# A change to a kernel

A Trainium2 kernel in Tile. Each change is traced through the code before it is run; then its result is given, and at the end why.

## The inputs

From the reference program:

~~~python
D_MODEL = 1024
BATCH = 1
SEQ = 1024
DEPTH = 2
DEC_BATCH = 8
DEC_SEQ = 8
PAST_LEN = 8192
PAGE_SIZE = 128
EPS = 1e-6
N_EVEN = (DEPTH + 1) // 2
N_ODD = DEPTH // 2
D_POOL = D_MODEL // 2
POOL_WINDOWS = (2, 4, 8, 16)
POOL_GROUPS = len(POOL_WINDOWS)
POOL_GC = D_POOL // POOL_GROUPS
POOL_PREV = max(POOL_WINDOWS) - 1
D_CONV = D_MODEL // 2
CONV_W = 3
D_AB_IN = D_POOL + 3 * D_CONV
D_SGU = D_MODEL
SGU_HEADS = 8
SGU_HD = D_SGU // SGU_HEADS
CHUNK = 128
D_FF = 4 * D_MODEL
kernel_name = "hybrid_pool_conv_sgu_decoder_step"
_drawn_inputs = setup_inputs
def setup_inputs(seed: int = 0) -> dict:
    key = jax.random.key(seed)
    ks = jax.random.split(key, 24)
    nrm = lambda k, shape, sc: jax.random.normal(k, shape, jnp.float32) * sc
    gain = lambda k, shape: 1.0 + 0.05 * jax.random.normal(k, shape, jnp.float32)
    return {
        "x_prompt": nrm(ks[0], (BATCH, SEQ, D_MODEL), 1.0),
        "x_sample": nrm(ks[1], (DEC_BATCH, DEC_SEQ, D_MODEL), 1.0),
        "state_pool": nrm(ks[2], (N_EVEN, DEC_BATCH, POOL_PREV, D_POOL), 1.0),
        "state_conv": nrm(ks[3], (N_EVEN, DEC_BATCH, CONV_W - 1, D_CONV), 1.0),
        "g_mix_pre": gain(ks[4], (DEPTH, D_MODEL)),
        "g_mix_post": gain(ks[5], (DEPTH, D_MODEL)),
        "g_ffn_pre": gain(ks[6], (DEPTH, D_MODEL)),
        "g_ffn_post": gain(ks[7], (DEPTH, D_MODEL)),
        "w_in_ab": nrm(ks[8], (N_EVEN, D_MODEL, D_AB_IN), D_MODEL ** -0.5),
        "w_pool_grp": nrm(ks[9], (N_EVEN, POOL_GROUPS, POOL_GC, POOL_GC), POOL_GC ** -0.5),
        "pool_scale": gain(ks[10], (N_EVEN, D_POOL)),
        "conv_w": nrm(ks[11], (N_EVEN, CONV_W, D_CONV), CONV_W ** -0.5),
        "w_out_ab": nrm(ks[12], (N_EVEN, D_POOL + D_CONV, D_MODEL), (D_POOL + D_CONV) ** -0.5),
        "w_uv": nrm(ks[13], (N_ODD, D_MODEL, 2 * D_SGU), D_MODEL ** -0.5),
        "g_v": gain(ks[14], (N_ODD, D_SGU)),
        "w_spatial": nrm(ks[15], (N_ODD, SGU_HEADS, CHUNK, CHUNK), CHUNK ** -0.5),
        "b_spatial": gain(ks[16], (N_ODD, SGU_HEADS, CHUNK)),
        "w_out_c": nrm(ks[17], (N_ODD, D_SGU, D_MODEL), D_SGU ** -0.5),
        "w_up": nrm(ks[18], (DEPTH, D_MODEL, D_FF), D_MODEL ** -0.5),
        "w_down": nrm(ks[19], (DEPTH, D_FF, D_MODEL), D_FF ** -0.5),
    }
def setup_inputs(seed=0):
    import zlib
    import numpy as np
    out = dict(_drawn_inputs(seed))
    spreads = {}
    factors = {}
    for name, (base, spread) in spreads.items():
        noise = np.random.default_rng([zlib.crc32(name.encode()), seed]).standard_normal(out[name].shape)
        drawn = base * np.exp(spread * noise) if base else spread * noise
        out[name] = __import__('jax').numpy.asarray(drawn.astype(out[name].dtype))
    for name, factor in factors.items():
        out[name] = (out[name] * factor).astype(out[name].dtype)
    return out
~~~

## The kernel

This version passes the check below.

~~~python
from collections import deque
from contextlib import ExitStack
import concourse.bass as bass
import concourse.tile as tile
from concourse import mybir
from concourse.masks import make_identity
from concourse._compat import with_exitstack
F32 = mybir.dt.float32
F32R = mybir.dt.float32r
AF = mybir.ActivationFunctionType
ALU = mybir.AluOpType
AX = mybir.AxisListType
P = 128
D = 1024
KT = D // P
EPS = 1e-6
CH = [(0, 384), (384, 384), (768, 320)]
NC = len(CH)
PROMPT2 = 256
NSLOT = 8
E_STEPS = 1
U_STEPS = 7
F_STEPS = 3
WINDOWS = (2, 4, 8, 16)
G_MIX_PRE, G_MIX_POST, G_FFN_PRE, G_FFN_POST, G_V, G_PS, G_CW = 0, 16, 32, 48, 64, 72, 76
class Weights:
    def __init__(self, nc, raw_pool, w_pool):
        self.nc, self.raw_pool, self.w_pool = nc, raw_pool, w_pool
        self.src, self.tiles, self.plan = [], {}, deque()
        self.started = 0
    def add(self, shape, views):
        ids = []
        for v in views:
            ids.append(len(self.src))
            self.src.append((shape, v))
        return ids
    def col(self, w, c0):
        v = w.rearrange("(k p) n -> p k n", p=P)[:, :, c0:c0 + P]
        self.plan.append((4, self.add((4, P), [v[:, 0:4], v[:, 4:8]])))
    def rows(self, w, starts):
        vs = [w[r:r + P, :].rearrange("p (k n) -> p k n", k=KT) for r in starts]
        lo = self.add((4, P), [v[:, 0:4] for v in vs])
        hi = self.add((4, P), [v[:, 4:8] for v in vs])
        for p in zip(lo, hi):
            self.plan.append((4, list(p)))
    def blk(self, w, k0, c0):
        v = w.rearrange("(k p) n -> p k n", p=P)[:, k0:k0 + 4, c0:c0 + 256]
        self.plan.append((2, self.add((2, 256), [v[:, 0:2], v[:, 2:4]])))
    def take(self, k):
        return [self.plan.popleft() for _ in range(k)]
    def prep(self):
        if self.started == len(self.src):
            return
        nc, i = self.nc, self.started
        self.started += 1
        (a, b), v = self.src[i]
        wt = self.w_pool.tile([P, 2, a, b], F32R, name="w", tag="w")
        self.tiles[i] = wt
        raw = self.raw_pool.tile([P, a, b], F32, name="raw", tag="raw")
        nc.sync.dma_start(out=raw, in_=v)
        nc.scalar.copy(out=wt[:, 0], in_=raw)
        nc.vector.tensor_tensor(out=wt[:, 1], in0=raw, in1=wt[:, 0].bitcast(F32), op=ALU.subtract)
    def get(self, piece, k):
        per, ids = piece
        t = self.tiles[ids[k // per]]
        return t[:, 0, k % per, :], t[:, 1, k % per, :]
    def done(self, piece, half=None):
        for s in (0, 1) if half is None else (half,):
            del self.tiles[piece[1][s]]
            self.prep()
@with_exitstack
def decoder_step(ctx: ExitStack, tc: tile.TileContext, I, O):
    nc = tc.nc
    (y_prompt, y_sample, npool_p, npool_s, nconv_p, nconv_s, nv_s) = O
    const = ctx.enter_context(tc.tile_pool(name="const", bufs=1))
    h_pool = ctx.enter_context(tc.tile_pool(name="h", bufs=1))
    a_pool = ctx.enter_context(tc.tile_pool(name="acc", bufs=1))
    x_pool = ctx.enter_context(tc.tile_pool(name="x", bufs=1))
    f_pool = ctx.enter_context(tc.tile_pool(name="f", bufs=3))
    w_pool = ctx.enter_context(tc.tile_pool(name="w", bufs=NSLOT))
    raw_pool = ctx.enter_context(tc.tile_pool(name="raw", bufs=3))
    rb_pool = ctx.enter_context(tc.tile_pool(name="rb", bufs=1))
    mix_pool = ctx.enter_context(tc.tile_pool(name="mix", bufs=1))
    bh_pool = ctx.enter_context(tc.tile_pool(name="bh", bufs=3))
    tmp_pool = ctx.enter_context(tc.tile_pool(name="tmp", bufs=5))
    sm = ctx.enter_context(tc.tile_pool(name="sm", bufs=2))
    ps_pool = ctx.enter_context(tc.tile_pool(name="ps", bufs=6, space=bass.MemoryType.PSUM))
    aux_pool = ctx.enter_context(tc.tile_pool(name="aux", bufs=2, space=bass.MemoryType.PSUM))
    dram = ctx.enter_context(tc.tile_pool(name="dram", bufs=1, space=bass.MemoryType.DRAM))
    W = Weights(nc, raw_pool, w_pool)
    def psum():
        return ps_pool.tile([P, 512], F32, name="ps", tag="ps")
    def aux():
        return aux_pool.tile([P, 512], F32, name="aux", tag="aux")
    def tmp():
        return tmp_pool.tile([P, 384], F32, name="tmp", tag="tmp")
    def fslot(c, dtype=F32R):
        return f_pool.tile([P, 2, CH[c][1]], dtype, name=f"f{c}", tag=f"f{c}")
    bg = deque()
    def pump(k):
        while k > 0 and bg:
            try:
                next(bg[0])
                k -= 1
            except StopIteration:
                bg.popleft()
    def drain():
        while bg:
            pump(1)
    ident = const.tile([P, P], F32, name="ident")
    make_identity(nc, ident)
    fold = const.tile([P, P], F32, name="fold")
    nc.vector.memset(fold, 0.0)
    for a in range(-3, 4):
        nc.gpsimd.affine_select(out=fold, in_=fold, pattern=[[-1, P]], compare_op=ALU.not_equal,
                                fill=1.0 / D, base=32 * a, channel_multiplier=1)
    eps_t = const.tile([P, 1], F32, name="eps_t")
    nc.vector.memset(eps_t, EPS)
    rc = const.tile([P, 4, 16], F32, name="rc")
    for i, w in enumerate(WINDOWS):
        nc.vector.memset(rc[:, i, :], 1.0 / w)
        for t in range(w - 1):
            nc.vector.memset(rc[:, i, t:t + 1], 1.0 / (t + 1))
    stage = [a_pool.tile([P, 3 if c < 2 else 2, D], F32, name=f"st{c}", tag=f"acc{c}") for c in range(NC)]
    stage_s = h_pool.tile([P, D], F32, name="st_s", tag="hl2")
    def staged(c, j):
        return stage_s[0:64] if (c, j) == (2, 2) else stage[c][:, j]
    def load_tokens(c, js=(0, 1, 2)):
        for j in js:
            r = CH[c][0] + j * P
            src = I["x_sample"].rearrange("b t d -> (b t) d") if (c, j) == (2, 2) else I["x_prompt"][0, r:r + P, :]
            nc.sync.dma_start(out=staged(c, j), in_=src)
    warm = const.tile([P, 1], F32, name="warm")
    nc.scalar.activation(out=warm, in_=eps_t, func=AF.Sqrt)
    load_tokens(0, [0])
    gin = tmp_pool.tile([P, P], F32, name="gin", tag="tmp")
    for q, (nm, o, r, v) in enumerate((
        ("g_mix_pre", G_MIX_PRE, 16, "l (k p) -> (l k) p"),
        ("g_mix_post", G_MIX_POST, 16, "l (k p) -> (l k) p"),
        ("g_ffn_pre", G_FFN_PRE, 16, "l (k p) -> (l k) p"),
        ("g_ffn_post", G_FFN_POST, 16, "l (k p) -> (l k) p"),
        ("g_v", G_V, 8, "l (k p) -> (l k) p"),
        ("pool_scale", G_PS, 4, "l (k p) -> (l k) p"),
        ("conv_w", G_CW, 12, "l w (k p) -> (l w k) p"),
    )):
        nc.sync.dma_start(out=gin[o:o + r, :], in_=I[nm].rearrange(v, p=P))
        if q in (2, 5):
            load_tokens(0, [1 + q // 3])
    gp = aux()
    nc.tensor.transpose(gp[:, 0:88], gin[0:88, :], ident[0:88, 0:88])
    gains = const.tile([P, 88], F32, name="gains")
    nc.vector.tensor_copy(out=gains, in_=gp[:, 0:88])
    def gcol(j):
        return gains[:, j:j + 1]
    w_in, w_out = I["w_in_ab"][0], I["w_out_ab"][0]
    U_, X_, B_, C_ = 0, 512, 1024, 1536
    for i in range(4):
        for o in (C_, X_, U_) if i == 0 else (U_, C_, X_):
            W.col(w_in, o + i * P)
        if 0 < i < 3:
            W.rows(w_out, [(i - 1) * P, 512 + (i - 1) * P])
        W.col(w_in, B_ + i * P)
    W.rows(w_out, [2 * P, 512 + 2 * P, 3 * P, 512 + 3 * P])
    FFN_PLAN = [("U", [0, 1, 2, 3]), ("D", [0, 1]), ("U", [4]), ("D", [2, 3])]
    for b in range(2, 14):
        FFN_PLAN += [("U", [2 * b + 1, 2 * b + 2]), ("D", [2 * b, 2 * b + 1])]
    FFN_PLAN += [("U", [29, 30, 31]), ("E", [28, 29, 30, 31])]
    SGU_PLAN = [("U", [0, 1, 2]), ("D", [0, 1]), ("U", [3, 4]), ("D", [2, 3]), ("U", [5, 6, 7]), ("E", [4, 5, 6, 7])]
    def list_plan(plan, wu, wd):
        for kind, ts_ in plan:
            if kind == "U":
                for j in ts_:
                    W.col(wu, j * P)
            else:
                W.rows(wd, [j * P for j in ts_])
    list_plan(FFN_PLAN, I["w_up"][0], I["w_down"][0])
    for cb in range(4):
        for kh in range(2):
            W.blk(I["w_uv"][0], kh * 4, D + cb * 256)
    list_plan(SGU_PLAN, I["w_uv"][0], I["w_out_c"][0])
    list_plan(FFN_PLAN, I["w_up"][1], I["w_down"][1])
    take = W.take
    for _ in range(3):
        W.prep()
    load_tokens(1)
    for _ in range(NSLOT - 3):
        W.prep()
    load_tokens(2)
    def mm3(out, terms):
        last = len(terms) - 1
        for j, (lh, ll, rh, rl) in enumerate(terms):
            nc.tensor.matmul(out, lhsT=lh, rhs=rh, start=(j == 0), stop=False)
            nc.tensor.matmul(out, lhsT=lh, rhs=rl, start=False, stop=False)
            nc.tensor.matmul(out, lhsT=ll, rhs=rh, start=False, stop=(j == last))
    X, H, RB, ACC, VTOK = {}, {}, {}, {}, {}
    def up_unit(p, c):
        n = CH[c][1]
        h = H[c]
        ps = psum()
        mm3(ps[:, 0:n], [W.get(p, k) + (h[0][:, k, :], h[1][:, k, :]) for k in range(KT)])
        return ps[:, 0:n]
    def rsqrt_small(src, n):
        v = sm.tile([P, n], F32, name="v", tag="v")
        y = sm.tile([P, n], F32, name="y", tag="y")
        t = sm.tile([P, n], F32, name="t", tag="t")
        nc.scalar.activation(out=y, in_=src, func=AF.Sqrt, bias=eps_t)
        nc.vector.tensor_scalar(out=v, in0=src, scalar1=EPS, scalar2=None, op0=ALU.add)
        nc.vector.reciprocal(out=y, in_=y)
        nc.vector.tensor_tensor(out=t, in0=v, in1=y, op=ALU.mult)
        nc.vector.tensor_tensor(out=t, in0=t, in1=y, op=ALU.mult)
        nc.vector.tensor_scalar(out=t, in0=t, scalar1=-0.5, scalar2=1.5, op0=ALU.mult, op1=ALU.add)
        nc.vector.tensor_tensor(out=y, in0=t, in1=y, op=ALU.mult)
        return v, y
    def rstat(ss, n, out, vtok=None, rtok=None):
        nb = n // 32
        tr = tmp()
        nc.vector.transpose(out=tr[:, 0:n], in_=ss[:, 0:n])
        red = sm.tile([P, 12], F32, name="red", tag="red")
        nc.vector.reduce_sum(out=red[:, 0:nb], in_=tr[:, 0:n].rearrange("p (b f) -> p b f", f=32), axis=AX.X)
        yield
        ap = aux()
        nc.tensor.matmul(ap[:, 0:nb], lhsT=fold, rhs=red[:, 0:nb], start=True, stop=True)
        v, y = rsqrt_small(ap[:, 0:nb], nb)
        yield
        if out is not None:
            nc.vector.transpose(out=out, in_=y.unsqueeze(2).broadcast_to([P, nb, 32]))
        for dst, src, last in ((vtok, v, 192), (rtok, y, 256)):
            if dst is None:
                continue
            for a in range(4):
                q = slice(32 * a, 32 * a + 32)
                if nb == 12:
                    nc.vector.tensor_copy(out=dst[q, 0:3], in_=src[q, a:12:4])
                else:
                    nc.vector.tensor_copy(out=dst[q, 0:2], in_=src[q, a:8:4])
                    b = last // 32 + a
                    if b < nb:
                        nc.vector.tensor_copy(out=dst[q, 2:3], in_=src[q, b:b + 1])
        yield
    def sq_add(m, src, ss, n):
        if m == 0:
            nc.scalar.activation(out=ss[:, 0:n], in_=src, func=AF.Square)
        else:
            t = tmp()
            nc.scalar.activation(out=t[:, 0:n], in_=src, func=AF.Square)
            nc.gpsimd.tensor_tensor(out=ss[:, 0:n], in0=ss[:, 0:n], in1=t[:, 0:n], op=ALU.add)
    def pre_tile(c, m, g, ss, src=None):
        n, x, h = CH[c][1], X[c][:, m, :], H[c]
        v = x if src is None else src
        nc.scalar.activation(out=h[0][:, m, :], in_=v, func=AF.Copy, scale=gcol(g + m))
        nc.vector.scalar_tensor_tensor(out=h[1][:, m, :], in0=v, scalar=gcol(g + m),
                                       in1=h[0][:, m, :].bitcast(F32), op0=ALU.mult, op1=ALU.subtract)
        if src is not None:
            (nc.scalar.copy if m % 2 else nc.vector.tensor_copy)(out=x, in_=src)
        if ss is not None:
            sq_add(m, x, ss, n)
    xd = [dram.tile([P, KT * n], F32, name=f"xd{c}") for c, (off, n) in enumerate(CH)]
    def pre_end(c, ss, spill, vtok):
        n = CH[c][1]
        if spill:
            nc.scalar.dma_start(out=xd[c], in_=X[c].rearrange("p k n -> p (k n)"))
        RB[c] = rb_pool.tile([P, n], F32, name=f"rb{c}", tag=f"rb{c}")
        if vtok:
            VTOK[c] = const.tile([P, 3], F32, name=f"vtok{c}", tag=f"vt{c}")
        yield from rstat(ss, n, RB[c], VTOK[c] if vtok else None)
    def new_h(c):
        shape = [P, KT, CH[c][1]]
        H[c] = (h_pool.tile(shape, F32R, name=f"hh{c}", tag=f"hh{c}"), h_pool.tile(shape, F32R, name=f"hl{c}", tag=f"hl{c}"))
    def reload_x(c):
        n = CH[c][1]
        X[c] = x_pool.tile([P, KT, n], F32, name=f"x{c}", tag=f"x{c}")
        nc.sync.dma_start(out=X[c].rearrange("p k n -> p (k n)"), in_=xd[c])
    def boundary(c, ss1, gpost, gpre, spill, vtok):
        n, x, acc = CH[c][1], X[c], ACC[c]
        rt = fslot(c, F32)
        rb1, ss2 = rt[:, 0, :], rt[:, 1, :]
        yield from rstat(ss1, n, rb1)
        new_h(c)
        def scale(m):
            eng = nc.gpsimd if m % 2 else nc.vector
            eng.tensor_tensor(out=acc[:, m, :], in0=acc[:, m, :], in1=rb1, op=ALU.mult)
        scale(1)
        scale(0)
        for m in range(KT):
            if m % 2 == 0 and m + 3 < KT:
                scale(m + 3)
            if m % 2 == 1 and m + 1 < KT:
                scale(m + 1)
            nc.vector.scalar_tensor_tensor(out=x[:, m, :], in0=acc[:, m, :], scalar=gcol(gpost + m),
                                           in1=x[:, m, :], op0=ALU.mult, op1=ALU.add)
            pre_tile(c, m, gpre, ss2)
            yield
        yield from pre_end(c, ss2, spill, vtok)
    OT = {}
    def out_tiles(c):
        n, x = CH[c][1], X[c]
        ot = h_pool.tile([P, 3 if c < 2 else 2, D], F32, name=f"ot{c}", tag=f"hl{c}")
        OT[c] = [ot[:, j] for j in range(3 if c < 2 else 2)]
        if c == 2:
            OT[c].append(w_pool.tile([P, D], F32, name="ot_s", tag="w")[0:64])
        for j, o in enumerate(OT[c]):
            r = o.shape[0]
            for g in range(2):
                ps = psum()
                for q in range(4):
                    nc.tensor.transpose(ps[0:r, q * P:(q + 1) * P], x[:, g * 4 + q, j * P:j * P + r], ident)
                nc.scalar.copy(out=o[:, g * 512:(g + 1) * 512], in_=ps[0:r, :])
                yield
    def final(c, ss1, gpost):
        off, n = CH[c]
        acc = ACC[c]
        for m in range(KT):
            nc.scalar.activation(out=acc[:, m, :], in_=acc[:, m, :], func=AF.Copy, scale=gcol(gpost + m))
            yield
        rtok = const.tile([P, 3], F32, name=f"rtok{c}", tag=f"vt{c}")
        yield from rstat(ss1, n, None, None, rtok)
        for j, o in enumerate(OT[c]):
            r = o.shape[0]
            for g in range(2):
                ps = psum()
                for q in range(4):
                    nc.tensor.transpose(ps[0:r, q * P:(q + 1) * P], acc[:, g * 4 + q, j * P:j * P + r], ident)
                oh = o[:, g * 512:(g + 1) * 512]
                nc.vector.scalar_tensor_tensor(out=oh, in0=ps[0:r, :], scalar=rtok[0:r, j:j + 1], in1=oh,
                                               op0=ALU.mult, op1=ALU.add)
                cols = slice(g * 512, (g + 1) * 512)
                if r == P:
                    dst = y_prompt[0, off + j * P:off + (j + 1) * P, cols]
                else:
                    dst = y_sample.rearrange("b t d -> (b t) d")[:, cols]
                nc.sync.dma_start(out=dst, in_=oh)
                yield
    def down_unit(c, ws, fs, first, ss1=None, steps=0):
        n, acc = CH[c][1], ACC[c]
        for m in range(KT):
            ps = psum()
            mm3(ps[:, 0:n], [W.get(p, m) + (f[:, 0, :], f[:, 1, :]) for p, f in zip(ws, fs)])
            if first:
                nc.scalar.copy(out=acc[:, m, :], in_=ps[:, 0:n])
            else:
                nc.vector.tensor_tensor(out=acc[:, m, :], in0=ps[:, 0:n], in1=acc[:, m, :], op=ALU.add)
            if ss1 is not None:
                sq_add(m, acc[:, m, :], ss1, n)
            if c == NC - 1 and m % 4 == 3:
                for p in ws:
                    W.done(p, m // 4)
            pump(steps)
    def split_f(c, src, f=None):
        f = fslot(c) if f is None else f
        nc.scalar.copy(out=f[:, 0, :], in_=src)
        nc.vector.tensor_tensor(out=f[:, 1, :], in0=src, in1=f[:, 0, :].bitcast(F32), op=ALU.subtract)
        return f
    def spare(c, where):
        shape = [P, 2, CH[c][1]]
        if where == "h":
            return h_pool.tile(shape, F32R, name=f"fh{c}", tag=f"hh{c}")
        if c < 2:
            return a_pool.tile(shape, F32R, name=f"fa{c}", tag=f"acc{c + 1}")
        return mix_pool.tile(shape, F32R, name="fm", tag="mixa")
    def new_acc(c):
        ACC[c] = a_pool.tile([P, KT, CH[c][1]], F32, name=f"acc{c}", tag=f"acc{c}")
    def last_block(ws, fs, gpost, gpre, spill=False, vtok=False):
        for c in range(NC):
            ss1 = tmp()
            down_unit(c, ws, [f[c] for f in fs], False, ss1, E_STEPS if gpre is not None else F_STEPS)
            bg.append(boundary(c, ss1, gpost, gpre, spill, vtok) if gpre is not None else final(c, ss1, gpost))
    def up_down(plan, evac, lead_in, gpost, gpre, spill, vtok, before_last=None):
        fs = {}
        for q, (kind, js) in enumerate(plan):
            ws = take(len(js))
            if kind == "U":
                pairs = list(zip(js, ws))
                spared = plan[-2][1][-1]
                if q == 0 and lead_in:
                    order = [(j, w, c) for c in range(NC) for j, w in pairs]
                else:
                    order = [(j, w, c) for j, w in pairs for c in range(NC)]
                for j, w, c in order:
                    f = None
                    if q == 0 and lead_in:
                        if j == 0:
                            while len(bg) > NC - 1 - c:
                                pump(1)
                            f = spare(c, "acc")
                    if j == spared:
                        f = spare(c, "h")
                    fs.setdefault(j, {})[c] = evac(j, c, w, f)
                    if c == NC - 1:
                        W.done(w)
                    pump(U_STEPS)
                if q == 0:
                    drain()
            elif kind == "D":
                first = js[0] == 0
                for c in range(NC):
                    if first:
                        new_acc(c)
                    down_unit(c, ws, [fs[j][c] for j in js], first)
                for j in js:
                    fs.pop(j)
            else:
                if before_last:
                    before_last()
                if gpre is None:
                    for c in range(NC):
                        bg.append(out_tiles(c))
                last_block(ws, [fs.pop(j) for j in js], gpost, gpre, spill, vtok)
    def begin(c):
        off, n = CH[c]
        X[c] = x_pool.tile([P, KT, n], F32, name=f"x{c}", tag=f"x{c}")
        ss = tmp()
        direct = c == 0
        if direct:
            new_h(c)
        def turn(ps, j, m):
            v = staged(c, j)[:, m * P:(m + 1) * P]
            r = v.shape[0]
            nc.tensor.transpose(ps[:, j * P:j * P + r], v, ident[0:r, 0:r])
        if direct:
            pss = [psum() if m < 6 else aux() for m in range(KT)]
            for j in range(3):
                for m in range(KT):
                    turn(pss[m], j, m)
            for m in range(KT):
                pre_tile(c, m, G_MIX_PRE, None, pss[m][:, 0:n])
            for m in range(KT):
                sq_add(m, X[c][:, m, :], ss, n)
        else:
            for m in range(KT):
                ps = aux()
                for j in range(3):
                    turn(ps, j, m)
                (nc.scalar.copy if m % 2 else nc.vector.tensor_copy)(out=X[c][:, m, :], in_=ps[:, 0:n])
                yield
        if not direct:
            new_h(c)
            for m in range(KT):
                pre_tile(c, m, G_MIX_PRE, ss)
                yield
        yield from pre_end(c, ss, True, False)
    for c in range(NC):
        bg.append(begin(c))
    while len(bg) > 2:
        pump(1)
    grp_raw = raw_pool.tile([P, 4, P], F32, name="grp_raw", tag="raw")
    nc.sync.dma_start(out=grp_raw, in_=I["w_pool_grp"][0].rearrange("g c d -> c g d"))
    grp = mix_pool.tile([P, 2, 4, P], F32R, name="grp", tag="mixa")
    nc.scalar.copy(out=grp[:, 0], in_=grp_raw)
    nc.vector.tensor_tensor(out=grp[:, 1], in0=grp_raw, in1=grp[:, 0].bitcast(F32), op=ALU.subtract)
    nc.scalar.dma_start(out=npool_s[0, :, 0:7, :], in_=I["state_pool"][0, :, 8:15, :])
    work = {}
    WU, WSA, WSB, WGC, WZ, WT, WY = 0, 400, 800, 1200, 1584, 1970, 2354
    W2U, W2SA, W2SB, W2GC, W2Z, W2T, W2Y = 0, 336, 672, 1008, 1328, 1650, 1970
    W2S = 2290
    class Work:
        def __init__(self, c):
            n = CH[c][1]
            t = x_pool.tile([P, 3072], F32, name=f"work{c}", tag=f"x{c}")
            o = (WU, WSA, WSB, WGC, WZ, WT, WY) if c < 2 else (W2U, W2SA, W2SB, W2GC, W2Z, W2T, W2Y)
            sizes = (16 + n, 16 + n, 16 + n, n, 2 + n, n, n)
            self.u, self.sa, self.sb, self.gc, self.z, self.t, self.y = [
                t[:, a:a + s] for a, s in zip(o, sizes)]
            if c == 2:
                self.us = t[:, W2S:W2S + 184].rearrange("p (b r) -> p b r", b=8)
                self.ssa = t[:, W2S + 184:W2S + 368].rearrange("p (b r) -> p b r", b=8)
                self.ssb = t[:, W2S + 368:W2S + 552].rearrange("p (b r) -> p b r", b=8)
                self.zs = t[:, W2S + 552:W2S + 632].rearrange("p (b r) -> p b r", b=8)
                self.zl = t[:, W2S + 632:W2S + 664]
    tt, stt, ts = nc.vector.tensor_tensor, nc.vector.scalar_tensor_tensor, nc.vector.tensor_scalar
    def lead(c, i):
        return CH[c][1] if c < 2 else PROMPT2
    def do_gc(i, c, p):
        wk = work[c]
        ps = up_unit(p, c)
        tt(out=wk.gc, in0=ps, in1=RB[c], op=ALU.mult)
    def do_xb(i, c, p):
        wk = work[c]
        n, nl = CH[c][1], lead(c, i)
        ps = up_unit(p, c)
        tt(out=wk.t, in0=ps, in1=RB[c], op=ALU.mult)
        tt(out=wk.z[:, 2:2 + n], in0=wk.t, in1=wk.gc, op=ALU.mult)
        if c == 0:
            nc.vector.memset(wk.z[:, 0:2], 0.0)
        else:
            nc.vector.tensor_copy(out=wk.z[:, 0:2], in_=work[c - 1].z[:, 384:386])
        cw = [gcol(G_CW + 4 * q + i) for q in range(3)]
        def conv(dst, z, s):
            ts(out=dst, in0=z(0), scalar1=cw[0], scalar2=None, op0=ALU.mult)
            stt(out=dst, in0=z(1), scalar=cw[1], in1=dst, op0=ALU.mult, op1=ALU.add)
            stt(out=dst, in0=z(2), scalar=cw[2], in1=dst, op0=ALU.mult, op1=ALU.add)
        if c == 2:
            zn = wk.z[:, 2 + nl:2 + n].rearrange("p (b r) -> p b r", b=8)
            sc = bh_pool.tile([P, P], F32, name="sc", tag="bh")
            nc.sync.dma_start(out=sc[0:16, :], in_=I["state_conv"][0, :, :, i * P:(i + 1) * P])
            ap = aux()
            nc.tensor.transpose(ap[:, 0:16], sc[0:16, :], ident[0:16, 0:16])
            nc.vector.tensor_copy(out=wk.zs[:, :, 0:2], in_=ap[:, 0:16].rearrange("p (b r) -> p b r", b=8))
            nc.vector.tensor_copy(out=wk.zs[:, :, 2:10], in_=zn)
            nc.vector.memset(wk.zl, 0.0)
            nc.vector.tensor_copy(out=wk.zl[:, 0:2], in_=wk.z[:, nl:nl + 2])
            nc.vector.tensor_copy(out=wk.zl[:, 2:18].rearrange("p (b r) -> p b r", b=8), in_=wk.zs[:, :, 8:10])
        conv(wk.t[:, 0:nl], lambda q: wk.z[:, q:q + nl], nl)
        if c == 2:
            conv(wk.t[:, nl:n].rearrange("p (b r) -> p b r", b=8), lambda q: wk.zs[:, :, q:q + 8], 64)
            ap = aux()
            nc.tensor.transpose(ap[0:32, 0:P], wk.zl, ident)
            zo = tmp()
            nc.vector.tensor_copy(out=zo[0:32, 0:P], in_=ap[0:32, 0:P])
            nc.scalar.dma_start(out=nconv_p[0, 0, :, i * P:(i + 1) * P], in_=zo[0:2, 0:P])
            nc.scalar.dma_start(out=nconv_s[0, :, :, i * P:(i + 1) * P], in_=zo[2:18, 0:P])
    def do_u(i, c, p):
        wk = work[c]
        n, nl, w = CH[c][1], lead(c, i), WINDOWS[i]
        ps = up_unit(p, c)
        tt(out=wk.u[:, 16:16 + n], in0=ps, in1=RB[c], op=ALU.mult)
        if c == 0:
            nc.vector.memset(wk.u[:, 0:16], 0.0)
        else:
            nc.vector.tensor_copy(out=wk.u[:, 0:16], in_=work[c - 1].u[:, 384:400])
        if c == 2:
            sp = bh_pool.tile([P, P], F32, name="sp", tag="bh")
            nc.sync.dma_start(out=sp[0:120, :],
                              in_=I["state_pool"].rearrange("a b r d -> (a b r) d")[:, i * P:(i + 1) * P])
            ap = aux()
            nc.tensor.transpose(ap[:, 0:120], sp[0:120, :], ident[0:120, 0:120])
            nc.vector.tensor_copy(out=wk.us[:, :, 0:15], in_=ap[:, 0:120].rearrange("p (b r) -> p b r", b=8))
            nc.vector.tensor_copy(out=wk.us[:, :, 15:23],
                                  in_=wk.u[:, 16 + nl:16 + n].rearrange("p (b r) -> p b r", b=8))
        def sums(src, bufs, at, total):
            cur, step, q = src, 1, 0
            while step < w:
                dst = bufs[q]
                a = 2 * step - 1
                tt(out=at(dst, a, total), in0=at(cur, a, total), in1=at(cur, a - step, total - step), op=ALU.add)
                cur, step, q = dst, step * 2, 1 - q
            return cur, bufs[q]
        flat = lambda v, a, b: v[:, a:b]
        cube = lambda v, a, b: v[:, :, a:b]
        s, d = sums(wk.u, (wk.sa, wk.sb), flat, 16 + nl)
        a0 = 0
        if c == 0:
            a0 = 16
            tt(out=d[:, 0:16], in0=s[:, 16:32], in1=rc[:, i, :], op=ALU.mult)
            tt(out=d[:, 0:16], in0=d[:, 0:16], in1=wk.u[:, 16:32], op=ALU.subtract)
        stt(out=d[:, a0:nl], in0=s[:, 16 + a0:16 + nl], scalar=1.0 / w, in1=wk.u[:, 16 + a0:16 + nl],
            op0=ALU.mult, op1=ALU.subtract)
        if c == 2:
            s2, _ = sums(wk.us, (wk.ssa, wk.ssb), cube, 23)
            stt(out=d[:, nl:n].rearrange("p (b r) -> p b r", b=8), in0=s2[:, :, 15:23], scalar=1.0 / w,
                in1=wk.us[:, :, 15:23], op0=ALU.mult, op1=ALU.subtract)
            ap = aux()
            nc.tensor.transpose(ap[:, 0:P], wk.u[:, 16 + 192:16 + 320], ident)
            uo = tmp()
            nc.scalar.copy(out=uo[:, 0:P], in_=ap[:, 0:P])
            nc.scalar.dma_start(out=npool_p[0, 0, :, i * P:(i + 1) * P], in_=uo[49:64, 0:P])
            nc.scalar.dma_start(out=npool_s[0, :, 7:15, i * P:(i + 1) * P], in_=uo[64:128, 0:P])
        return split_f(c, d[:, 0:n])
    def do_grp(i, c, f):
        n = CH[c][1]
        ps = psum()[:, 0:n]
        mm3(ps, [(grp[:, 0, i, :], grp[:, 1, i, :], f[:, 0, :], f[:, 1, :])])
        ya = fslot(c)
        nc.scalar.activation(out=ya[:, 0, :], in_=ps, func=AF.Copy, scale=gcol(G_PS + i))
        stt(out=ya[:, 1, :], in0=ps, scalar=gcol(G_PS + i), in1=ya[:, 0, :].bitcast(F32),
            op0=ALU.mult, op1=ALU.subtract)
        return ya
    def do_gb(i, c, p, f=None):
        wk = work[c]
        ps = up_unit(p, c)
        tt(out=wk.y, in0=ps, in1=RB[c], op=ALU.mult)
        tt(out=wk.y, in0=wk.y, in1=wk.t, op=ALU.mult)
        return split_f(c, wk.y, f)
    ya, yb, df = {}, {}, {}
    ws = take(4)
    for c in range(NC):
        while len(bg) > NC - 1 - c:
            pump(1)
        work[c] = Work(c)
        do_gc(0, c, ws[0])
        pump(U_STEPS)
        do_xb(0, c, ws[1])
        pump(U_STEPS)
        df.setdefault(0, {})[c] = do_u(0, c, ws[2])
        pump(U_STEPS)
        yb.setdefault(0, {})[c] = do_gb(0, c, ws[3])
        pump(U_STEPS)
    for p in ws:
        W.done(p)
    drain()
    for c in range(NC):
        ya.setdefault(0, {})[c] = do_grp(0, c, df[0][c])
        new_acc(c)
    for i in range(1, 4):
        ws = take(3)
        for c in range(NC):
            work[c] = Work(c)
            df.setdefault(i, {})[c] = do_u(i, c, ws[0])
        W.done(ws[0])
        for fn, w in ((do_gc, ws[1]), (do_xb, ws[2])):
            for c in range(NC):
                fn(i, c, w)
            W.done(w)
        if i < 3:
            ws = take(2)
            for c in range(NC):
                down_unit(c, ws, [ya[i - 1][c], yb[i - 1][c]], i == 1)
        for c in range(NC):
            ya.setdefault(i, {})[c] = do_grp(i, c, df[i][c])
        w = take(1)[0]
        for c in range(NC):
            yb.setdefault(i, {})[c] = do_gb(i, c, w, spare(c, "h") if i == 3 else None)
        W.done(w)
    for c in range(NC):
        reload_x(c)
    last_block(take(4), [ya[2], yb[2], ya[3], yb[3]], G_MIX_POST, G_FFN_PRE)
    def ffn(layer, gpre, spill, vtok):
        def evac(j, c, p, f):
            n = CH[c][1]
            ps = up_unit(p, c)
            t = tmp()[:, 0:n]
            stt(out=t, in0=ps, scalar=0.0, in1=RB[c], op0=ALU.max, op1=ALU.mult)
            nc.scalar.activation(out=t, in_=t, func=AF.Square)
            return split_f(c, t, f)
        up_down(FFN_PLAN, evac, True, G_FFN_POST + 8 * layer, gpre, spill, vtok)
    ffn(0, G_MIX_PRE + 8, True, True)
    V, VSS = {}, {}
    def v_unit(cb, c, j, ws):
        t0 = j * P if not (c == 2 and j == 2) else 192
        h = H[c]
        ps = psum()[:, 0:256]
        terms = []
        for q, p in enumerate(ws):
            for k in range(4):
                kk = q * 4 + k
                terms.append((h[0][:, kk, t0:t0 + P], h[1][:, kk, t0:t0 + P]) + W.get(p, k))
        mm3(ps, terms)
        nc.vector.tensor_copy(out=V[c][:, j, cb * 256:(cb + 1) * 256], in_=ps)
        sq = tmp()
        nc.scalar.activation(out=sq[:, 0:256], in_=ps, func=AF.Square, accum_out=VSS[c][:, j, cb:cb + 1])
    def v_norm(c):
        ss = sm.tile([P, 3], F32, name="vss", tag="vss")
        nc.vector.reduce_sum(out=ss, in_=VSS[c], axis=AX.X)
        ve = sm.tile([P, 3], F32, name="ve", tag="ve")
        ts(out=ve, in0=VTOK[c], scalar1=EPS, scalar2=-EPS, op0=ALU.mult, op1=ALU.add)
        ts(out=ss, in0=ss, scalar1=1.0 / D, scalar2=None, op0=ALU.mult)
        tt(out=ss, in0=ss, in1=ve, op=ALU.add)
        _, rv = rsqrt_small(ss, 3)
        for j in range(3):
            ts(out=V[c][:, j, :], in0=V[c][:, j, :], scalar1=rv[:, j:j + 1], scalar2=None, op0=ALU.mult)
        if c == 2:
            for g in range(2):
                gv = fslot(0, F32).rearrange("p a n -> p (a n)")[:, 0:512]
                nc.sync.dma_start(out=gv, in_=I["g_v"][:, g * 512:(g + 1) * 512].broadcast_to([P, 512]))
                o = fslot(1, F32).rearrange("p a n -> p (a n)")[:, 0:512]
                tt(out=o[64:128, :], in0=V[c][64:128, 2, g * 512:(g + 1) * 512], in1=gv[64:128, :], op=ALU.mult)
                nc.scalar.dma_start(out=nv_s[0].rearrange("b t d -> (b t) d")[:, g * 512:(g + 1) * 512],
                                    in_=o[64:128, :])
    ws = take(4)
    for c in range(NC):
        while len(bg) > NC - 1 - c:
            pump(1)
        V[c] = x_pool.tile([P, 3, D], F32, name=f"v{c}", tag=f"x{c}")
        VSS[c] = const.tile([P, 3, 4], F32, name=f"vss{c}")
        for cb in range(2):
            for j in range(3):
                v_unit(cb, c, j, ws[2 * cb:2 * cb + 2])
                pump(4)
            if c == NC - 1:
                W.done(ws[2 * cb])
                W.done(ws[2 * cb + 1])
    drain()
    wT = mix_pool.tile([P, 8, P], F32, name="wT", tag="mixa")
    for g in range(2):
        r = raw_pool.tile([P, 4, P], F32, name="sp_raw", tag="raw")
        nc.sync.dma_start(out=r, in_=I["w_spatial"][0, g * 4:(g + 1) * 4].rearrange("h t s -> t h s"))
        nc.gpsimd.affine_select(out=r, in_=r, pattern=[[0, 4], [-1, P]], compare_op=ALU.is_ge,
                                fill=0.0, base=0, channel_multiplier=1)
        ap = aux()
        for q in range(4):
            nc.tensor.transpose(ap[:, q * P:(q + 1) * P], r[:, q, :], ident)
        nc.vector.tensor_copy(out=wT[:, g * 4:(g + 1) * 4, :], in_=ap.rearrange("p (h t) -> p h t", h=4))
    sel = bh_pool.tile([P, P], F32, name="sel", tag="bh")
    nc.vector.memset(sel[0:8, :], 0.0)
    for a in range(8):
        nc.gpsimd.affine_select(out=sel[0:8, :], in_=sel[0:8, :], pattern=[[-1, P]], compare_op=ALU.not_equal,
                                fill=1.0, base=64 + 8 * a, channel_multiplier=1)
    mk = bh_pool.tile([P, P], F32, name="mk", tag="bh")
    nc.vector.memset(mk[:, 0:8], 1.0)
    nc.gpsimd.affine_select(out=mk[:, 0:8], in_=mk[:, 0:8], pattern=[[-8, 8]], compare_op=ALU.is_ge,
                            fill=0.0, base=-64, channel_multiplier=1)
    nc.gpsimd.affine_select(out=mk[:, 0:8], in_=mk[:, 0:8], pattern=[[8, 8]], compare_op=ALU.is_ge,
                            fill=0.0, base=64 + 7, channel_multiplier=-1)
    blk = mix_pool.tile([P, 8, 8, 8], F32, name="blk", tag="mixb")
    ap = aux()
    nc.tensor.matmul(ap[:, 0:64].rearrange("p (h t) -> p h t", h=8), lhsT=sel[0:8, :], rhs=wT[0:8, :, 0:8],
                     start=True, stop=True)
    tt(out=blk, in0=ap[:, 0:64].rearrange("p (h t) -> p h t", h=8).unsqueeze(2).broadcast_to([P, 8, 8, 8]),
       in1=mk[:, 0:8].unsqueeze(1).unsqueeze(3).broadcast_to([P, 8, 8, 8]), op=ALU.mult)
    for cb in (2, 3):
        ws = take(2)
        for c in range(NC):
            for j in range(3):
                v_unit(cb, c, j, ws)
            if cb == 3:
                v_norm(c)
        for p in ws:
            W.done(p)
    bh = {}
    def sgu(hd, c, p, f):
        n = CH[c][1]
        if c == 0:
            bh[hd] = bh_pool.tile([P, P], F32, name="bh", tag="bh")
            nc.sync.dma_start(out=bh[hd], in_=I["b_spatial"][0, hd:hd + 1, :].broadcast_to([P, P]))
        ps = up_unit(p, c)
        ap = aux()
        cols = slice(hd * P, (hd + 1) * P)
        full = 3 if c < 2 else 2
        for j in range(full):
            nc.tensor.matmul(ap[:, j * P:(j + 1) * P], lhsT=V[c][:, j, cols], rhs=wT[:, hd, :], start=True, stop=True)
        if c == 2:
            nc.tensor.matmul(ap[:, 256:320], lhsT=V[c][:, 2, cols], rhs=blk[:, hd].rearrange("p b t -> p (b t)"),
                             start=True, stop=True)
        sv = tmp()[:, 0:n]
        nl = full * P
        stt(out=sv[:, 0:nl].rearrange("p (j t) -> p j t", t=P), in0=ap[:, 0:nl].rearrange("p (j t) -> p j t", t=P),
            scalar=gcol(G_V + hd), in1=bh[hd].unsqueeze(1).broadcast_to([P, full, P]), op0=ALU.mult, op1=ALU.add)
        if c == 2:
            stt(out=sv[:, 256:320].rearrange("p (b t) -> p b t", t=8),
                in0=ap[:, 256:320].rearrange("p (b t) -> p b t", t=8), scalar=gcol(G_V + hd),
                in1=bh[hd][:, 0:8].unsqueeze(1).broadcast_to([P, 8, 8]), op0=ALU.mult, op1=ALU.add)
        t = tmp()[:, 0:n]
        tt(out=t, in0=ps, in1=RB[c], op=ALU.mult)
        tt(out=t, in0=t, in1=sv, op=ALU.mult)
        return split_f(c, t, f)
    def back():
        for c in range(NC):
            reload_x(c)
    up_down(SGU_PLAN, sgu, False, G_MIX_POST + 8, G_FFN_PRE + 8, False, False, back)
    ffn(1, None, False, False)
    drain()
    assert not W.plan
_INS = ['x_prompt', 'x_sample', 'state_pool', 'state_conv', 'g_mix_pre', 'g_mix_post', 'g_ffn_pre', 'g_ffn_post',
        'w_in_ab', 'w_pool_grp', 'pool_scale', 'conv_w', 'w_out_ab', 'w_uv', 'g_v', 'w_spatial', 'b_spatial',
        'w_out_c', 'w_up', 'w_down']
_OUTS = [((1, 1024, 1024), 'float32'), ((8, 8, 1024), 'float32'), ((1, 1, 15, 512), 'float32'),
         ((1, 8, 15, 512), 'float32'), ((1, 1, 2, 512), 'float32'), ((1, 8, 2, 512), 'float32'),
         ((1, 8, 8, 1024), 'float32')]
def kernel(**inputs):
    import numpy as _np
    import concourse.bacc as _bacc
    import concourse.tile as _tile
    from concourse import mybir as _mybir
    from concourse.bass_utils import run_bass_kernel_spmd as _run
    nc = _bacc.Bacc("TRN2", target_bir_lowering=False, num_devices=1, dynamic_dma_scratch_size=512)
    arrays, ins, outs = {}, {}, []
    for name in _INS:
        a = _np.ascontiguousarray(inputs[name])
        arrays[f"in_{name}_dram"] = a
        ins[name] = nc.dram_tensor(f"in_{name}_dram", a.shape, _mybir.dt.from_np(a.dtype), kind="ExternalInput").ap()
    for i, (shape, dtype) in enumerate(_OUTS):
        dt = _mybir.dt.from_np(_np.dtype(dtype))
        outs.append(nc.dram_tensor(f"out_{i}_dram", shape, dt, kind="ExternalOutput").ap())
    with _tile.TileContext(nc) as tc:
        decoder_step(tc, ins, outs)
    r = _run(nc, [arrays], core_ids=[0])
    return tuple(r.results[0][f"out_{i}_dram"] for i in range(len(_OUTS)))
~~~

## The check

Each version is built for the chip and then run in the instruction-level simulator with its race detector on. The run must end, and the outputs must be finite and agree with the reference within bounds. A version can fail by a data race, a semaphore race, a deadlock, NaN or inf, wrong values, a read of memory that it has not written, or a refusal by the build. The simulator fills memory that was never written with NaN and refuses most reads of bytes that still belong to an earlier tile. Tile gives a tile its slot at its first write; tiles of one tag take their slots in the order in which the code first writes them, while other ready work may be reordered; a deadlock over slots is found when the kernel is built. The race detector takes semaphore waits and drains, with what follows from them, as order. Queue order serves between TensorE's matmuls and transposes, except in the row-tile case below; on another engine it does not order a compute instruction's write after an earlier compute instruction's read, whatever the distance. It also counts as data races, when nothing orders them, two engines on one PSUM bank and 32-partition quadrant, reads included; two matmuls from different row tiles of one tiling mode into one bank and quadrant; and two Pool instructions in which different Q7 cores both read or both write the same 16 partitions, the cores being counted from each operand's start partition. A wait on an engine's compute instruction covers its earlier compute instructions. Most reads of SBUF or PSUM bytes last written under another tensor's name are refused, padding included.

## Change 1, to the kernel above

~~~diff
--- before.py
+++ after.py
@@ -19,8 +19,10 @@
 PROMPT2 = 256
 NSLOT = 8
 E_STEPS = 1
+FOLD_GAP = 3
 U_STEPS = 7
 F_STEPS = 3
+G_STEPS = 3
 WINDOWS = (2, 4, 8, 16)
 G_MIX_PRE, G_MIX_POST, G_FFN_PRE, G_FFN_POST, G_V, G_PS, G_CW = 0, 16, 32, 48, 64, 72, 76
 class Weights:
@@ -46,6 +48,9 @@
     def blk(self, w, k0, c0):
         v = w.rearrange("(k p) n -> p k n", p=P)[:, k0:k0 + 4, c0:c0 + 256]
         self.plan.append((2, self.add((2, 256), [v[:, 0:2], v[:, 2:4]])))
+    def down(self, w, k0, nk, m):
+        v = w.rearrange("(k p) n -> p k n", p=P)[:, k0:k0 + nk, m * P:(m + 1) * P]
+        self.plan.append((4, self.add((4, P), [v[:, q:q + 4] for q in range(0, nk, 4)])))
     def take(self, k):
         return [self.plan.popleft() for _ in range(k)]
     def prep(self):
@@ -65,7 +70,7 @@
         t = self.tiles[ids[k // per]]
         return t[:, 0, k % per, :], t[:, 1, k % per, :]
     def done(self, piece, half=None):
-        for s in (0, 1) if half is None else (half,):
+        for s in range(len(piece[1])) if half is None else (half,):
             del self.tiles[piece[1][s]]
             self.prep()
 @with_exitstack
@@ -161,10 +166,9 @@
             W.rows(w_out, [(i - 1) * P, 512 + (i - 1) * P])
         W.col(w_in, B_ + i * P)
     W.rows(w_out, [2 * P, 512 + 2 * P, 3 * P, 512 + 3 * P])
-    FFN_PLAN = [("U", [0, 1, 2, 3]), ("D", [0, 1]), ("U", [4]), ("D", [2, 3])]
-    for b in range(2, 14):
-        FFN_PLAN += [("U", [2 * b + 1, 2 * b + 2]), ("D", [2 * b, 2 * b + 1])]
-    FFN_PLAN += [("U", [29, 30, 31]), ("E", [28, 29, 30, 31])]
+    MIDDLE = (["x", "hh", "hl", "x", "hh", "x", "hh", "hl"], [[0], [1, 2], [3], [4], [5], [6, 7]])
+    LAST = (["x", "hh", "hl", "x", "hh", "hl", "x", "hh"], [[0], [1, 2], [3], [4, 5], [6], [7]])
+    NFF = 32
     SGU_PLAN = [("U", [0, 1, 2]), ("D", [0, 1]), ("U", [3, 4]), ("D", [2, 3]), ("U", [5, 6, 7]), ("E", [4, 5, 6, 7])]
     def list_plan(plan, wu, wd):
         for kind, ts_ in plan:
@@ -173,12 +177,19 @@
                     W.col(wu, j * P)
             else:
                 W.rows(wd, [j * P for j in ts_])
-    list_plan(FFN_PLAN, I["w_up"][0], I["w_down"][0])
+    def list_ffn(wu, wd, groups):
+        for j in range(NFF):
+            W.col(wu, j * P)
+        for g in groups:
+            for _ in range(NC if g is groups[-1] else 1):
+                for m in range(KT):
+                    W.down(wd, 4 * g[0], 4 * len(g), m)
+    list_ffn(I["w_up"][0], I["w_down"][0], MIDDLE[1])
     for cb in range(4):
         for kh in range(2):
             W.blk(I["w_uv"][0], kh * 4, D + cb * 256)
     list_plan(SGU_PLAN, I["w_uv"][0], I["w_out_c"][0])
-    list_plan(FFN_PLAN, I["w_up"][1], I["w_down"][1])
+    list_ffn(I["w_up"][1], I["w_down"][1], LAST[1])
     take = W.take
     for _ in range(3):
         W.prep()
@@ -193,6 +204,13 @@
             nc.tensor.matmul(out, lhsT=lh, rhs=rl, start=False, stop=False)
             nc.tensor.matmul(out, lhsT=ll, rhs=rh, start=False, stop=(j == last))
     X, H, RB, ACC, VTOK = {}, {}, {}, {}, {}
+    READY = {}
+    def until_ready(c):
+        while len(bg) > NC - c or not READY.get(c):
+            pump(1)
+    def until_normed(c):
+        while len(bg) > NC - 1 - c:
+            pump(1)
     def up_unit(p, c):
         n = CH[c][1]
         h = H[c]
@@ -217,7 +235,8 @@
         nc.vector.transpose(out=tr[:, 0:n], in_=ss[:, 0:n])
         red = sm.tile([P, 12], F32, name="red", tag="red")
         nc.vector.reduce_sum(out=red[:, 0:nb], in_=tr[:, 0:n].rearrange("p (b f) -> p b f", f=32), axis=AX.X)
-        yield
+        for _ in range(FOLD_GAP):
+            yield
         ap = aux()
         nc.tensor.matmul(ap[:, 0:nb], lhsT=fold, rhs=red[:, 0:nb], start=True, stop=True)
         v, y = rsqrt_small(ap[:, 0:nb], nb)
@@ -257,6 +276,7 @@
     xd = [dram.tile([P, KT * n], F32, name=f"xd{c}") for c, (off, n) in enumerate(CH)]
     def pre_end(c, ss, spill, vtok):
         n = CH[c][1]
+        READY[c] = True
         if spill:
             nc.scalar.dma_start(out=xd[c], in_=X[c].rearrange("p k n -> p (k n)"))
         RB[c] = rb_pool.tile([P, n], F32, name=f"rb{c}", tag=f"rb{c}")
@@ -359,10 +379,12 @@
         return mix_pool.tile(shape, F32R, name="fm", tag="mixa")
     def new_acc(c):
         ACC[c] = a_pool.tile([P, KT, CH[c][1]], F32, name=f"acc{c}", tag=f"acc{c}")
+    fd = [dram.tile([P, NFF, n], F32, name=f"fd{c}") for c, (off, n) in enumerate(CH)]
     def last_block(ws, fs, gpost, gpre, spill=False, vtok=False):
         for c in range(NC):
             ss1 = tmp()
             down_unit(c, ws, [f[c] for f in fs], False, ss1, E_STEPS if gpre is not None else F_STEPS)
+            READY[c] = False
             bg.append(boundary(c, ss1, gpost, gpre, spill, vtok) if gpre is not None else final(c, ss1, gpost))
     def up_down(plan, evac, lead_in, gpost, gpre, spill, vtok, before_last=None):
         fs = {}
@@ -440,8 +462,6 @@
         yield from pre_end(c, ss, True, False)
     for c in range(NC):
         bg.append(begin(c))
-    while len(bg) > 2:
-        pump(1)
     grp_raw = raw_pool.tile([P, 4, P], F32, name="grp_raw", tag="raw")
     nc.sync.dma_start(out=grp_raw, in_=I["w_pool_grp"][0].rearrange("g c d -> c g d"))
     grp = mix_pool.tile([P, 2, 4, P], F32R, name="grp", tag="mixa")
@@ -469,9 +489,11 @@
     tt, stt, ts = nc.vector.tensor_tensor, nc.vector.scalar_tensor_tensor, nc.vector.tensor_scalar
     def lead(c, i):
         return CH[c][1] if c < 2 else PROMPT2
-    def do_gc(i, c, p):
+    def do_gc(i, c, p, normed=True):
         wk = work[c]
         ps = up_unit(p, c)
+        if not normed:
+            until_normed(c)
         tt(out=wk.gc, in0=ps, in1=RB[c], op=ALU.mult)
     def do_xb(i, c, p):
         wk = work[c]
@@ -573,10 +595,9 @@
     ya, yb, df = {}, {}, {}
     ws = take(4)
     for c in range(NC):
-        while len(bg) > NC - 1 - c:
-            pump(1)
+        until_ready(c)
         work[c] = Work(c)
-        do_gc(0, c, ws[0])
+        do_gc(0, c, ws[0], False)
         pump(U_STEPS)
         do_xb(0, c, ws[1])
         pump(U_STEPS)
@@ -612,16 +633,95 @@
         W.done(w)
     for c in range(NC):
         reload_x(c)
-    last_block(take(4), [ya[2], yb[2], ya[3], yb[3]], G_MIX_POST, G_FFN_PRE)
+    last_block(take(4), [ya[2], yb[2], ya[3], yb[3]], G_MIX_POST, G_FFN_PRE, True)
     def ffn(layer, gpre, spill, vtok):
-        def evac(j, c, p, f):
+        gpost = G_FFN_POST + 8 * layer
+        UNITS, GROUPS = LAST if gpre is None else MIDDLE
+        st = {}
+        def hidden(j, c, ps):
             n = CH[c][1]
-            ps = up_unit(p, c)
             t = tmp()[:, 0:n]
             stt(out=t, in0=ps, scalar=0.0, in1=RB[c], op0=ALU.max, op1=ALU.mult)
-            nc.scalar.activation(out=t, in_=t, func=AF.Square)
-            return split_f(c, t, f)
-        up_down(FFN_PLAN, evac, True, G_FFN_POST + 8 * layer, gpre, spill, vtok)
+            nc.scalar.activation(out=st[c][:, j % KT, :], in_=t, func=AF.Square)
+            if j % 2:
+                nc.scalar.dma_start(out=fd[c][:, j - 1:j + 1, :], in_=st[c][:, (j - 1) % KT:j % KT + 1, :])
+        lead = take(4)
+        for c in range(NC):
+            until_ready(c)
+            for j, w in enumerate(lead):
+                ps = up_unit(w, c)
+                if j == 0:
+                    until_normed(c)
+                    st[c] = a_pool.tile([P, KT, CH[c][1]], F32, name=f"fs{c}", tag=f"acc{c}")
+                hidden(j, c, ps)
+                if c == NC - 1:
+                    W.done(w)
+                pump(U_STEPS)
+        drain()
+        F = {}
+        def load(u):
+            for c in range(NC):
+                n = CH[c][1]
+                pool = x_pool if UNITS[u] == "x" else h_pool
+                F[u, c] = pool.tile([P, 4, 2, n], F32R, name=f"F{u}_{c}", tag=f"{UNITS[u]}{c}")
+                for q in (0, 2):
+                    nc.gpsimd.dma_start(out=F[u, c][:, q:q + 2, 1, :].bitcast(F32),
+                                        in_=fd[c][:, 4 * u + q:4 * u + q + 2, :])
+        def split(u, c):
+            f = F[u, c]
+            nc.scalar.copy(out=f[:, :, 0, :], in_=f[:, :, 1, :].bitcast(F32))
+            tt(out=f[:, :, 1, :], in0=f[:, :, 1, :].bitcast(F32), in1=f[:, :, 0, :].bitcast(F32), op=ALU.subtract)
+        for j in range(4, NFF):
+            w = take(1)[0]
+            for c in range(NC):
+                hidden(j, c, up_unit(w, c))
+            W.done(w)
+            if j == 8:
+                load(0)
+            if j in (12, 14, 16):
+                split(0, (j - 12) // 2)
+        def products(g, w, m, c):
+            n = CH[c][1]
+            ps = psum()[:, 0:n]
+            mm3(ps, [W.get(w, 4 * i + q) + (F[u, c][:, q, 0, :], F[u, c][:, q, 1, :])
+                     for i, u in enumerate(GROUPS[g]) for q in range(4)])
+            acc = ACC[c]
+            if g == 0:
+                nc.scalar.copy(out=acc[:, m, :], in_=ps)
+            else:
+                tt(out=acc[:, m, :], in0=ps, in1=acc[:, m, :], op=ALU.add)
+        for g in range(len(GROUPS) - 1):
+            for u in GROUPS[g + 1]:
+                load(u)
+            todo = [(u, c) for u in GROUPS[g + 1] for c in range(NC)]
+            for m in range(KT):
+                w = take(1)[0]
+                for c in range(NC):
+                    if g == 0 and m == 0:
+                        new_acc(c)
+                    products(g, w, m, c)
+                W.done(w)
+                left = KT - 1 - m
+                while todo and len(todo) > 2 * left:
+                    split(*todo.pop(0))
+            for u in GROUPS[g]:
+                for c in range(NC):
+                    del F[u, c]
+        for c in range(NC):
+            reload_x(c)
+        if gpre is None:
+            for c in range(NC):
+                bg.append(out_tiles(c))
+        for c in range(NC):
+            n, ss1 = CH[c][1], tmp()
+            for m in range(KT):
+                w = take(1)[0]
+                products(len(GROUPS) - 1, w, m, c)
+                W.done(w)
+                sq_add(m, ACC[c][:, m, :], ss1, n)
+                pump(G_STEPS)
+            READY[c] = False
+            bg.append(boundary(c, ss1, gpost, gpre, spill, vtok) if gpre is not None else final(c, ss1, gpost))
     ffn(0, G_MIX_PRE + 8, True, True)
     V, VSS = {}, {}
     def v_unit(cb, c, j, ws):
@@ -657,8 +757,7 @@
                                     in_=o[64:128, :])
     ws = take(4)
     for c in range(NC):
-        while len(bg) > NC - 1 - c:
-            pump(1)
+        until_ready(c)
         V[c] = x_pool.tile([P, 3, D], F32, name=f"v{c}", tag=f"x{c}")
         VSS[c] = const.tile([P, 3, 4], F32, name=f"vss{c}")
         for cb in range(2):
@@ -735,7 +834,7 @@
     def back():
         for c in range(NC):
             reload_x(c)
-    up_down(SGU_PLAN, sgu, False, G_MIX_POST + 8, G_FFN_PRE + 8, False, False, back)
+    up_down(SGU_PLAN, sgu, False, G_MIX_POST + 8, G_FFN_PRE + 8, True, False, back)
     ffn(1, None, False, False)
     drain()
     assert not W.plan
~~~

### Trace

1. Hunks in order.
- Constants `FOLD_GAP = 3`, `G_STEPS = 3`.
- `Weights.down`: pieces of 1 or 2 tiles of tag `w`, shape (4, P).
- `done` loops over `len(piece[1])`.
- `FFN_PLAN` is replaced by `MIDDLE`/`LAST`: tags x/hh/hl per unit of 4 hidden tiles.
- `list_ffn`: 32 column pieces, 8 down pieces per group, the last group three times.
- `READY`, `until_ready`, `until_normed`: emission order only.
- `rstat` yields three times before the fold matmul.
- `pre_end` sets `READY`; DRAM tiles `fd[c]`; `last_block` clears `READY`.
- The first `while len(bg) > 2` goes; `grp` is emitted before `begin(0)`.
- `do_gc` gains `normed`; the layer-0 loop uses `until_ready`.
- The first `last_block` spills X.
- New `ffn`: `st` on tag `acc{c}`, `fd` written from ScalarE, `F` loaded by `nc.gpsimd.dma_start`, `split`, `products`, `reload_x`.
- The V loop uses `until_ready`; the SGU `up_down` spills.

2. Weight plan. `ffn` takes 4 + 28 column pieces, 5 × 8 down pieces, then 3 × 8 for the last group; `list_ffn` lists the same. The groups are unequal lists, so `g is groups[-1]` holds once. `W.get(w, 4*i+q)` uses `per` 4, so index 7 is tile 1, row 3. At most 8 tiles are live (`lead`), equal to `NSLOT`. `assert not W.plan` holds.

3. Can `until_ready` spin in Python on an empty `bg`? `READY[c]` is set inside `pre_end` of a generator still queued. In the layer-0 loop, for c=0, `len(bg)` is 3, not above `NC - 0`; pumping runs to the first yield after `READY[0] = True`. In `ffn`, `until_normed(0)` pops it, and c=1 starts with length 2. The V loop has 6 × `pump(4)` = 24 steps per chunk and needs only H; `VTOK` is read in `v_norm`, after `drain()`. Each loop ends.

4. Spill against slot reuse. `pre_end` runs the spill DMA and the start of `rstat` before its first yield, so `xd[c]` is written in program order before `Work(c)`, `V[c]` or `F` claims tag `x{c}`. `begin(0)` has no yield before that point. Both boundaries that precede an `ffn` now spill, so `reload_x` reads current data.

5. `RB[c]` read early? `do_gc(..., False)` and `hidden` at j=0 both follow `until_normed(c)`, which exhausts the generator holding the final `nc.vector.transpose(out=out...)`. One `ps` slot stays held meanwhile; `rstat` uses `aux`, two slots, none held.

6. `tmp` with 5 slots. In the last loop `ss1` of chunk 0 is read at the first pump of chunk 1, m=0. `rt = fslot(c, F32)` holds `ss2`. Pumps per chunk are 24; a boundary has 5 + 8 + 5 = 18 yields, so boundary 0 ends inside chunk 1. Live long-lived tiles are two `ss1` at most, plus `tr` and `t`, each released by an instruction emitted directly after. For layer 1, `out_tiles` costs 6 yields plus pops; `final` has 8 + 5 + 6 = 19; finals lag, so up to three `ss1` are live: 18 steps in chunk 0, final 0 in chunk 1, final 1 in chunk 2. Two are live in practice, with room for transients.

7. `st[c]` on `acc{c}`, one slot. The old ACC is last read in the boundary's m loop, emitted before `until_normed` ends. Ring index `j % 8`: j=1 stores columns 0:2, j=9 rewrites column 1 after the DMA read of j=1, a dependency on the same tile; j=31 stores 6:8 into `fd[:, 30:32]`. `new_acc(c)` at g=0, m=0 waits for that last DMA, already emitted.

8. `F` slots for MIDDLE. Size 4·2·n·4 = 12288 bytes for n=384, equal to the X and H tiles. u0 takes x at j=8 (X is spilled; `fd[:, 0:4]` written at j=1, 3). At g=0 units 1, 2 take hh, hl: H is last read at j=31. g=1 loads u3 (x, freed by group 0), g=2 u4 (hh), g=3 u5 (x), g=4 u6 (hh, group 3 done) and u7 (hl). `reload_x` follows group 4, which held x. `new_h(c)` in the boundary follows chunk c's products. LAST: groups x | hh,hl | x | hh,hl | x | hh; `ot` on `hl{c}` follows group 3, and X follows group 4. No tile on these `x`, `hh` and `hl` tags waits on a later-emitted reader. `ot_s` on tag `w` needs one of 8 slots: at that point 24 single-tile pieces remain and 8 are prepped. `out_tiles(2)` runs at pump steps 13 to 18, around m=4 of chunk 0. All 8 slots then hold prepped weights, and `ot_s` waits for the next one to free.

9. That wait followed through. After `done` at m=4 (piece 4), pieces 5 to 12 are prepped. `ot_s` is first written at j=2, later: steps 1-6 are `out_tiles(0)`, 7-12 chunk 1, 13-18 chunk 2, with j=2, g=0 at step 17, in m=5 after `done`. Pieces 6 to 13 then hold all 8 slots; piece 13 took the slot of piece 5. The `nc.scalar.copy` into `ot_s` needs piece 6 released, by matmuls of m=6 emitted later, which depend on `F`, a written weight and a `ps` slot, not on `ot_s`. Tile may reorder ready work, so m=6 can run first and free the slot. Piece 14 then waits for piece 7, and so on with 7 slots. `acc` adds are on VectorE and the squares on ScalarE are independent. `ot_s` is released only in `final(2)`, while the weights keep cycling through the other seven. The held transpose keeps one of 6 `ps` slots. No cycle forms.

10. `split` schedule. `while todo and len(todo) > 2 * left` empties at left=0; with 6 items splits start at m=5, with 3 at m=6. u0 splits at j=12, 14, 16 for c=0, 1, 2. Every half 0 is written before its matmuls. The in-place subtract reads half 1 after the ScalarE copy, on one tile. All `F` views start at partition 0.

11. Legality of the `F` load. The Trainium skill, DMA: Bandwidth & Descriptors, says a float32r destination always casts and casting is GpSimd only; the destination here is bitcast to F32 and the queue is GpSimd, so either way it is allowed. It is, however, the first GpSimd DMA in the kernel; every earlier `dma_start` is on sync or scalar. The same page says SWDGE descriptors live in rings in an SBUF carveout, and the Trainium skill, Debugging Trainium Hangs, gives it as 16 KiB per partition and names overflow as a hang cause. The kernel builds with `dynamic_dma_scratch_size=512`, 1/32 of that. Each load has 128 × 2 destination runs, of 1536 bytes for n=384: 256 descriptors of 16 bytes, 4096 bytes a side, 16 per engine plus completion, 272 bytes per ring over 16 partitions. One DMA fits 512 bytes per partition on that reading; two in flight do not, and `load` issues six in a row. How the builder counts against this size is not printed.

12. Space: new tiles reuse tags at no larger size; `fd` is DRAM. The removed `while` carried no device wait.

13. Weighing. Slots, indices and emission order close. The open points are the 512-byte scratch under the new GpSimd DMAs and the ninth `w` tile. Neither yields a certain failure from the printed lines: one DMA fits the ring, and the slot wait is on independent work. The riskiest new access is the `F` load into `[:, q:q + 2, 1, :].bitcast(F32)`, closed by the earlier `fd[c][:, j - 1:j + 1, :]` stores and by `split` before `products`. The forecast is a pass, with a refusal over descriptor space as the next most likely result.

Verdict before the run: it passes the check (chance of passing: 52 in 100).

### Result

The version passed the check. It also gave the right result on a Trainium2 chip.

## Why change 1 passed

A near version deadlocked:

~~~text
DeadlockException: Deadlock detected!
Tile ot0_18967 (needed by I-18973, InstTensorCopy from kernel.py::328) is waiting for a slot of tag 'hl0' of pool 'h' (bufs=1); all of that tag's slots are held by F7_0_18526.
Tile ps_19043 (needed by I-19044, InstMatmult from kernel.py::203) is waiting for a slot of tag 'ps' (without tag= or offset=, a tile's tag is its name) of pool 'ps' (bufs=6); all of that tag's slots are held by ps_18968, ps_18974, ps_18980, ps_19025, ps_19031, ps_19037.
[cut]
~~~

From that version to this one (the hunks that bear on the fault; 4 others are left out):

~~~diff
--- before.py
+++ after.py
@@ -167,6 +167,6 @@
         W.col(w_in, B_ + i * P)
     W.rows(w_out, [2 * P, 512 + 2 * P, 3 * P, 512 + 3 * P])
-    UNITS = ["x", "hh", "hl", "x", "hh", "x", "hh", "hl"]
-    GROUPS = [[0], [1, 2], [3], [4], [5], [6, 7]]
+    MIDDLE = (["x", "hh", "hl", "x", "hh", "x", "hh", "hl"], [[0], [1, 2], [3], [4], [5], [6, 7]])
+    LAST = (["x", "hh", "hl", "x", "hh", "hl", "x", "hh"], [[0], [1, 2], [3], [4, 5], [6], [7]])
     NFF = 32
     SGU_PLAN = [("U", [0, 1, 2]), ("D", [0, 1]), ("U", [3, 4]), ("D", [2, 3]), ("U", [5, 6, 7]), ("E", [4, 5, 6, 7])]
@@ -178,17 +178,17 @@
             else:
                 W.rows(wd, [j * P for j in ts_])
-    def list_ffn(wu, wd):
+    def list_ffn(wu, wd, groups):
         for j in range(NFF):
             W.col(wu, j * P)
-        for g in GROUPS:
-            for _ in range(NC if g is GROUPS[-1] else 1):
+        for g in groups:
+            for _ in range(NC if g is groups[-1] else 1):
                 for m in range(KT):
                     W.down(wd, 4 * g[0], 4 * len(g), m)
-    list_ffn(I["w_up"][0], I["w_down"][0])
+    list_ffn(I["w_up"][0], I["w_down"][0], MIDDLE[1])
     for cb in range(4):
         for kh in range(2):
             W.blk(I["w_uv"][0], kh * 4, D + cb * 256)
     list_plan(SGU_PLAN, I["w_uv"][0], I["w_out_c"][0])
-    list_ffn(I["w_up"][1], I["w_down"][1])
+    list_ffn(I["w_up"][1], I["w_down"][1], LAST[1])
     take = W.take
     for _ in range(3):
@@ -639,4 +637,5 @@
     def ffn(layer, gpre, spill, vtok):
         gpost = G_FFN_POST + 8 * layer
+        UNITS, GROUPS = LAST if gpre is None else MIDDLE
         st = {}
         def hidden(j, c, ps):
~~~

The tightest place is the one-slot tag `hl{c}` in the last layer, shared by the `F` units and by `ot` in `out_tiles`. The rule comes from the code and the message. A tile's first write waits until the earlier holder's last reader has run, and each PSUM tile feeding that write stays held meanwhile.

In the near version both layers ended on group `[6, 7]`, with unit 7 on `hl`. `F7_0` is released only after the products of m=7 of chunk 0. `out_tiles(0)` is pumped inside that loop, three steps per m. After m=1 its six transposed `ps` tiles (3 values of j × 2 of g) all wait to be copied into `ot0`. These are likely the six holders named in the message. The `mm3` of m=2, likely `ps_19043`, finds no slot, so `F7_0` is never released. The build gave no program.

The line that prevents this is `UNITS, GROUPS = LAST if gpre is None else MIDDLE`. In `LAST`, `hl` is last held by unit 5 in group `[4, 5]`, whose products are emitted before `out_tiles`. The final group `[7]` sits on `hh`. `list_ffn(..., LAST[1])` keeps the weight pieces matched to these groups. `MIDDLE` may keep `hl` in its final group, because `new_h(c)` is emitted after chunk c's products.

The trace in hindsight. Step 8 decided it: "`ot` on `hl{c}` follows group 3".

Step 9's "keeps one of 6 `ps` slots" is false. Pump steps 17 and 18 both fall in m=5, so two are held and four remain; no cycle forms.

Step 3's "c=1 starts with length 2" is false. After `until_normed(0)` the four `pump(U_STEPS)` calls give 28 steps, more than the 18 yields of boundary 1, so c=1 starts with length 1; the loops still end.

Step 6's "up to three `ss1` are live" is false. Two is the most, since `final(0)` reads its `ss1` at m=2 of chunk 1.

Step 11's "One DMA fits 512 bytes per partition... two in flight do not" rested on a guess about the ring layout and on builder code that is not printed. The build and the chip run settle that doubt. The build settles the wait of `ot_s` for a `w` slot.

To carry over. When new tiles borrow a one-slot tag and a pumped background generator also claims it, check that the last holder's readers are emitted before the generator's first write. Where they are not, count the PSUM slots the generator holds while it waits against the pool's `bufs`.
